# A change to a kernel

A Trainium2 kernel in Tile. Each change is traced through the code before it is run; then its result is given, and at the end why.

## The inputs

From the reference program:

~~~python
D_MODEL = 2048
BATCH = 1
SEQ = 512
DEPTH = 1
CTX_LEN = 256
GRID_W = 64
N_MIXERS = 2
N_HEADS = 16
HEAD_DIM = D_MODEL // N_HEADS
WIN_ROWS = 8
WIN_COLS = 16
Q_COLS = 16
K_COLS = Q_COLS + WIN_COLS
POOL_WINDOWS = (2, 4, 8, 16)
N_POOL_GROUPS = len(POOL_WINDOWS)
POOL_GROUP = D_MODEL // N_POOL_GROUPS
D_FF = -(-8 * D_MODEL // (3 * 256)) * 256
N_ADA = 6
LN_EPS = 1e-5
DN_ALPHA = (2 * DEPTH) ** 0.25
DN_BETA = (8 * DEPTH) ** -0.25
N_NA_LAYERS = len([i for i in range(DEPTH) if i % N_MIXERS == 0])
N_POOL_LAYERS = DEPTH - N_NA_LAYERS
kernel_name = "hybrid_natten_pool_deepnorm_dit"
_drawn_inputs = setup_inputs
def setup_inputs(seed: int = 0) -> dict:
    key = jax.random.key(seed)
    ks = jax.random.split(key, 20)
    f32 = jnp.float32
    def nrm(k, shape, s):
        return jax.random.normal(k, shape, f32) * s
    v_scale = jnp.concatenate([jnp.ones((2 * D_MODEL,), f32), jnp.full((D_MODEL,), DN_BETA, f32)])
    return {
        "x": nrm(ks[0], (BATCH, SEQ, D_MODEL), 1.0),
        "c": nrm(ks[1], (BATCH, D_MODEL), 1.0),
        "ctx": nrm(ks[2], (BATCH, CTX_LEN, D_MODEL), 1.0),
        "c_ctx": nrm(ks[3], (D_MODEL,), 1.0),
        "ada_w": nrm(ks[4], (DEPTH, D_MODEL, N_ADA * D_MODEL), 0.5 * D_MODEL ** -0.5),
        "ada_b": nrm(ks[5], (DEPTH, N_ADA * D_MODEL), 0.02),
        "ln_mix_g": 1.0 + nrm(ks[6], (DEPTH, D_MODEL), 0.02),
        "ln_mix_b": nrm(ks[7], (DEPTH, D_MODEL), 0.02),
        "ln_ffn_g": 1.0 + nrm(ks[8], (DEPTH, D_MODEL), 0.02),
        "ln_ffn_b": nrm(ks[9], (DEPTH, D_MODEL), 0.02),
        "na_w_qkv": nrm(ks[10], (N_NA_LAYERS, D_MODEL, 3 * D_MODEL), D_MODEL ** -0.5) * v_scale,
        "na_w_o": nrm(ks[11], (N_NA_LAYERS, D_MODEL, D_MODEL), DN_BETA * D_MODEL ** -0.5),
        "na_rpb": nrm(ks[12], (N_NA_LAYERS, N_HEADS, 2 * WIN_ROWS - 1, 2 * WIN_COLS - 1), 0.1),
        "pool_w": nrm(ks[13], (N_POOL_LAYERS, N_POOL_GROUPS, POOL_GROUP, POOL_GROUP), DN_BETA * POOL_GROUP ** -0.5),
        "pool_scale": 1.0 + nrm(ks[14], (N_POOL_LAYERS, D_MODEL), 0.05),
        "ffn_w_in": nrm(ks[15], (DEPTH, D_MODEL, 2 * D_FF), D_MODEL ** -0.5),
        "ffn_w_out": nrm(ks[16], (DEPTH, D_FF, D_MODEL), DN_BETA * D_FF ** -0.5),
    }
def setup_inputs(seed=0):
    import zlib
    import numpy as np
    out = dict(_drawn_inputs(seed))
    spreads = {}
    factors = {'ctx': 7.255,
     'c_ctx': 3.069,
     'ada_b': 6.55,
     'ln_mix_g': 2.779,
     'ln_mix_b': 2.808,
     'ln_ffn_g': 23.764,
     'ln_ffn_b': 22.959,
     'na_rpb': 200.0}
    for name, (base, spread) in spreads.items():
        noise = np.random.default_rng([zlib.crc32(name.encode()), seed]).standard_normal(out[name].shape)
        drawn = base * np.exp(spread * noise) if base else spread * noise
        out[name] = __import__('jax').numpy.asarray(drawn.astype(out[name].dtype))
    for name, factor in factors.items():
        out[name] = (out[name] * factor).astype(out[name].dtype)
    return out
~~~

## The kernel

This version passes the check below. Parts that the changes do not touch are left out, as marked.

~~~python
from contextlib import ExitStack
import numpy as np
import concourse.bass as bass
import concourse.tile as tile
from concourse import mybir
from concourse.masks import make_identity
F32 = mybir.dt.float32
F32R = mybir.dt.float32r
AF = mybir.ActivationFunctionType
ALU = mybir.AluOpType
AX = mybir.AxisListType
PSUM = bass.MemoryType.PSUM
DRAM = bass.MemoryType.DRAM
P = 128
D = 2048
KT = D // P
T = 512
# ... lines 18 to 23 left out
ALPHA = 2.0 ** 0.25
# ... lines 25 to 27 left out
RP = 48
RPLEN = 15 * RP + 16
U = 1024
HT = T // 2
F0 = 3
PARTS = ((0, 8), (8, 7), (15, 7))
RAWBUFS = {"wraw": None, "r11": 2, "r22": 2, "r21": 1, "r12": 1}
GROUPS = {0: (0, 1), 1: (0, 1, 2), 2: (1, 2, 3), 3: (2, 3)}
MOFF = {0: (384, 256), 1: (0, 384), 2: (0, 384), 3: (640, 256)}
def build(tc, ins, out):
    nc = tc.nc
    with ExitStack() as top:
        base = top.enter_context(tc.tile_pool(name="base", bufs=1))
        wp = top.enter_context(tc.tile_pool(name="wp", bufs=3))
        dp = top.enter_context(tc.tile_pool(name="dp", bufs=1, space=DRAM))
        psp = top.enter_context(tc.tile_pool(name="psp", bufs=1, space=PSUM))
        def bank(i, name):
            return psp.tile([P, T], F32, tag=f"b{i}", name=name)
        turn = {"mm": 0, "all": 0}
# ... lines 47 to 49 left out
        def any_bank(name):
            turn["all"] += 1
            return bank((turn["all"] - 1) % 8, name)
        act_hi = [None] * KT
        act_lo = [None] * KT
        ablk = [None] * 4
        def new_act(k, n):
            if k % 4 == 0:
                ablk[k // 4] = base.tile([P, 4, 2, T], F32R, tag=f"a{k // 4}", name=f"a{k // 4}_{n}")
            act_hi[k], act_lo[k] = (ablk[k // 4][:, k % 4, i] for i in range(2))
            return act_hi[k], act_lo[k]
        def split(hi, lo, src):
            nc.scalar.copy(hi, src)
            nc.vector.tensor_tensor(out=lo, in0=src, in1=hi.bitcast(F32), op=ALU.subtract)
        def mm(ps, a, b, start, stop):
            nc.tensor.matmul(ps, a, b, start=start, stop=stop, skip_group_check=True)
        def mm3(ps, ah, al, bh, bl, start, stop):
            mm(ps, ah, bh, start, False)
            mm(ps, ah, bl, False, False)
            mm(ps, al, bh, False, stop)
        rp = [None]
        rtags = [["wraw"], 0]
        def raw_tile(name, tag=None):
            if tag is None:
                tag = rtags[0][rtags[1] % len(rtags[0])]
                rtags[1] += 1
            return rp[0].tile([P, U], F32, tag=tag, name=f"wr_{name}", bufs=RAWBUFS.get(tag))
        def pieces(raw, name, n=U):
            hi = wp.tile([P, U], F32R, tag="whi", name=f"wh_{name}")
# ... lines 79 to 81 left out
        def unit(src, name, n=U):
            raw = raw_tile(name)
            nc.sync.dma_start(raw[:, :n], src)
            return pieces(raw, name, n)
# ... lines 86 to 95 left out
        ones = base.tile([P, P], F32, name="ones")
        nc.gpsimd.memset(ones, 1.0 / D)
        eps_t = base.tile([P, 1], F32, name="eps_t")
        nc.gpsimd.memset(eps_t, EPS)
        eps_sq = base.tile([P, 1], F32, name="eps_sq")
# ... lines 101 to 126 left out
        with ExitStack() as ph1:
# ... lines 128 to 131 left out
                return [pa.tile([P, T], F32R, tag=f"q{i}", name=f"q{h}_{i}", bufs=2) for i in "hl"]
            def new_k(h):
                return [pa.tile([P, T + C], F32R, tag=f"k{i}", name=f"k{h}_{i}", bufs=2) for i in "hl"]
            def new_v(hp):
                return [[pa.tile([P, 2 * P], F32R, tag=f"v{t}{i}", name=f"v{hp}_{t}{i}") for i in "hl"]
                        for t in range(6)]
# ... lines 138 to 191 left out
            with tc.tile_pool(name="p0", bufs=6) as p0:
# ... lines 193 to 218 left out
            def attn(h, q, k, v):
# ... lines 220 to 275 left out
                def pvm(i):
                    t = order[i]
                    th, tl, o, n = st["t", i]
                    if i == 0:
                        st["o"] = bank(7, f"o{h}")
                    mm3(st["o"][:, o:o + n], v[t][0][:, vs], v[t][1][:, vs], th[:, :n], tl[:, :n], i == 0, i == 5)
                def step(i):
                    if i < 6:
                        trans(i)
# ... lines 285 to 297 stand in the diff
                pend.extend(steps)
                rate[0], rate[1] = len(pend) / points, 0.0
            def pop():
# ... lines 301 to 359 left out
            for hp in range(1, NH // 2):
# ... lines 361 to 366 left out
                for i in range(2):
                    h = hp * 2 + i
                    q, k = new_q(h), new_k(h)
                    q_block(h, q)
                    ada_more(1)
                    k_block(h, k)
# ... lines 373 to 379 stand in the diff
                orw = orws[h // 2][:, h % 2 * T:h % 2 * T + T]
                nc.sync.dma_start(orw, oT[h])
                split(*new_act(h, "o"), orw)
            def wo_half(n, ps, u, hl=None, ks=range(8)):
                hi, lo = hl or unit(ins["w_o"][n, :, u * U:(u + 1) * U], f"o{n}_{u}")
                for kk in ks:
                    kt = u * 8 + kk
                    s_ = slice(kk * P, (kk + 1) * P)
                    mm3(ps, hi[:, s_], lo[:, s_], act_hi[kt], act_lo[kt], kt == 0, kt == KT - 1)
                    if kk % 2:
                        pop()
                return hi, lo
# ... lines 392 to 394 left out
            ys = [mm_bank(f"y{n}") for n in range(3)]
            for n in range(3):
                wo_half(n, ys[n], 0)
                if n == 0:
                    for h in range(8, NH - 1):
                        o_load(h)
            u1 = [wo_half(n, ys[n], 1, None, range(7)) for n in range(3)]
# ... lines 402 to 407 stand in the diff
            rp[0] = ph2.enter_context(tc.tile_pool(name="p2r", bufs=1))
            rtags[:] = [["r11", "r22", "r21", "r12"], 0]
            cst = p2.tile([P, 64], F32, name="cst")
            g1c, sh2, sc2p, g2c = (ada[:, 16 * i:16 * i + 16] for i in range(4))
            mg, mb, fg, fb = (pv[:, 64 + 16 * i:80 + 16 * i] for i in range(4))
            ag, ab, gg, gb = (cst[:, 16 * i:16 * i + 16] for i in range(4))
            nc.vector.tensor_scalar_mul(ag, mg, ALPHA)
            nc.vector.tensor_scalar_mul(ab, mb, ALPHA)
            nc.vector.tensor_tensor(out=gg, in0=mg, in1=sc2p, op=ALU.mult)
            nc.vector.tensor_tensor(out=gb, in0=mb, in1=sc2p, op=ALU.mult)
            nc.vector.tensor_tensor(out=gb, in0=gb, in1=sh2, op=ALU.add)
# ... lines 419 to 512 stand in the diff
                    if tag[0] == "a":
                        self.cuts = [(0, h, base.tile([P, 8, 2, HT], F32R, tag=tag, name=f"{s}_{name}"))]
                    else:
                        self.cuts = [(0, 7, px.tile([P, 7, 2, HT], F32R, tag=tag, name=f"{s}_{name}"))]
                        if h == 8:
                            self.cuts.append((7, 8, px.tile([P, 1, 2, HT], F32R, tag=f"{tag}k", name=f"{s}k_{name}")))
                def __call__(self, k, i):
                    for k0, k1, t in self.cuts:
                        if k < k1:
                            return t[:, k - k0, i]
                def fill(self, a, b, src):
# ... lines 524 to 533 stand in the diff
                if f % 2 == 0:
                    hid[q] = [cu_new(2 * q % 8 + i, f"h{q}_{i}").rearrange("p (c t) -> p c t", t=HT) for i in range(2)]
                return hid[q][0][:, f % 2 * 2:f % 2 * 2 + 2].rearrange("p c t -> p (c t)")
            def h_done(f):
# ... lines 538 to 544 left out
                for n, src in (("B11", b[:, 0]), ("B21", b[:, 2]), ("B22", b[:, 3]), ("T3", t[:, 0]), ("T2", t[:, 1]),
                               ("T1", t[:, 2]), ("T4", t[:, 3])):
                    nc.gpsimd.dma_start(setD[n][q], src)
            def glu(f, pg, pu):
                sg = h_tile(f)
# ... lines 550 to 619 stand in the diff
                def sub(self, out, a, b, op=ALU.subtract):
                    n = self.h * P
                    nc.vector.tensor_tensor(out=self.r[out][:, :n], in0=self.r[a][:, :n], in1=self.r[b][:, :n], op=op)
                def prep(self, p):
                    if p == "P4":
                        self.sub("21", "11", "21")
                    src = {"P1": "11", "P4": "22", "P7": "21", "P2": "12", "P6": "22", "P3": "12", "P5": "11"}[p]
# ... lines 627 to 633 left out
                def mul(self, p, mid=None):
# ... lines 635 to 647 left out
                def post(self, p):
                    b0, b1, b2 = self.ps
# ... lines 650 to 656 left out
                    elif p == "P5":
                        e = self.e
                        nc.vector.tensor_tensor(out=e[:, 0:2], in0=b1.rearrange("p (c t) -> p c t", t=HT),
                                                in1=e[:, 2:3].broadcast_to([P, 2, HT]), op=ALU.add)
                        nc.vector.tensor_tensor(out=e[:, 2], in0=b1[:, HA], in1=e[:, 1], op=ALU.add)
# ... lines 662 to 738 stand in the diff
                def square(self, n, cs):
                    sq = raw_tile(f"sqe{n}{cs.start}", "r11")[:, :HT]
                    nc.scalar.activation(sq, self.tile(n, cs), AF.Square)
# ... lines 742 to 753 stand in the diff
                    mm(ps[:, HA], ones, self.tile(n, cs), False, True)
# ... lines 755 to 767 stand in the diff
                def pair2(self, ap):
                    return ap.rearrange("p (n t) -> p n t", n=1).broadcast_to([P, 2, HT])
                def centre_pe(self, cs):
                    nmu = self.st[cs.start][3]
# ... lines 772 to 783 left out
                def recip(self, cs):
                    nc.vector.reciprocal(self.st[cs.start][2], self.st[cs.start][1])
                def apply(self, j, cs):
                    rs = self.st[cs.start][2]
                    src = self.two(j, cs)
                    if j in PEJ:
                        src = self.st[cs.start, j].rearrange("p (n t) -> p n t", n=2)
# ... lines 791 to 795 left out
                def mul(self, p):
                    Pair.mul(self, p, self.mid if p == "P5" else None)
                def mid(self):
                    self.sums0(HA)
                    self.sums1(1, HA, self.sqa)
                    self.var(HA)
# ... lines 802 to 808 stand in the diff
                    elif p == "P4":
                        self.acc(1, 0, b2[:, HB])
# ... lines 811 to 823 stand in the diff
                        self.acc(1, 1, b0[:, HB])
                        self.acc(0, 1, b0[:, HB])
                    elif p == "P5":
                        self.acc(1, 1, b1[:, HA])
# ... lines 828 to 841 stand in the diff
                        self.apply(j, HA)
                    self.var(HB)
                    for j in sb[3:]:
                        self.centre(j, HA)
# ... lines 846 to 850 left out
                    for j in sb[:3]:
                        self.centre(j, HB)
                        self.apply(j, HB)
                    for j in PEJ:
                        self.apply(j, HB)
# ... lines 856 to 867 stand in the diff
                    self.f0, self.h = PARTS[part]
                    self.cuts = ((0, 4), (4, self.h))
                def load(self):
                    self.z = {}
                    for i, p in enumerate(ORDER):
                        x = MOVES[p]
                        for c, (k0, k1) in enumerate(self.cuts):
                            t = cu_new((2 * i + c) % 8, f"z{self.part}_{x}{c}")[:, :(k1 - k0) * HT]
                            nc.sync.dma_start(k256(t), setD[x][self.f0 + k0:self.f0 + k1].rearrange("k p t -> p k t"))
                            self.z[x, c] = t
                        yield p
                def after(self, p):
# ... lines 880 to 886 stand in the diff
            pairs = [p for st in stages for p in st]
            ends = {}
            at = 0
# ... lines 890 to 924 stand in the diff
    for j, (off, n) in ((1, MOFF[1]), (0, MOFF[0]), (3, MOFF[3])):
        c = j * BAND + q
        ws = np.clip(c - 8, 0, COLS - 16)
        for d, g in enumerate(GROUPS[j]):
# ... lines 929 to 932 left out
def _lay(inp):
# ... lines 934 to 958 left out
    order = [2 * f + i for f0, h in PARTS for i in range(2) for f in range(f0, f0 + h)]
# ... lines 960 to 964 left out
    return r
def kernel(**inputs):
# ... lines 967 to 973 stand in the diff
    with tile.TileContext(nc) as tc:
        build(tc, aps, out)
# ... lines 976 to 979 left out
~~~

## The check

Each version is built for the chip and then run in the instruction-level simulator with its race detector on. The run must end, and the outputs must be finite and agree with the reference within bounds. A version can fail by a data race, a semaphore race, a deadlock, NaN or inf, wrong values, a read of memory that it has not written, or a refusal by the build. The simulator fills memory that was never written with NaN and refuses most reads of bytes that still belong to an earlier tile. Tile gives a tile its slot at its first write; tiles of one tag take their slots in the order in which the code first writes them, while other ready work may be reordered; a deadlock over slots is found when the kernel is built.

## Change 1, to the kernel above

~~~diff
--- before.py
+++ after.py
@@ -285,13 +285,15 @@
                     if i > 0:
                         pvm(i - 1)
                     if i == 6 and h == NH - 1:
-                        split(*new_act(h, "o"), st["o"])
+                        nc.vector.tensor_copy(orws[h // 2][:, T:], st["o"])
+                        split(*new_act(h, "o"), orws[h // 2][:, T:])
                     elif i == 6:
                         ob = stage(f"ob{h}")
                         nc.vector.tensor_copy(ob, st["o"])
                         nc.gpsimd.dma_start(oT[h], ob)
                 return ([lambda j=j: score(j) for j in range(NB)]
                         + [lambda i=i: step(i) for i in range(7)])
+            orws = {}
             pend = []
             rate = [0.0, 0.0]
             def enqueue(steps, points):
@@ -373,7 +375,6 @@
                     ada_more(2)
                     flush()
                     enqueue(attn(h, q, k, v), 16 if i == 0 else 24)
-            orws = {}
             def o_load(h):
                 if h % 2 == 0:
                     orws[h // 2] = cu_tile(h // 2, F32, f"orw{h // 2}")
@@ -402,6 +403,9 @@
             flush()
             for n in range(3):
                 wo_half(n, ys[n], 1, u1[n], [7])
+            ys.append(bank(3, "y3"))
+            for u in range(2):
+                wo_half(3, ys[3], u)
             ada_more(64)
         with ExitStack() as ph2:
             p2 = ph2.enter_context(tc.tile_pool(name="p2", bufs=1))
@@ -419,94 +423,46 @@
             HA, HB, FULL = slice(0, HT), slice(HT, T), slice(0, T)
             def y_tile(shape, name):
                 return p2.tile(shape, F32, tag="y", name=name, bufs=2)
-            def sqrt_set(name):
-                d = p2.tile([P, 1], F32, tag="sqd", name=name)
-                nc.scalar.activation(d, eps_t, AF.Sqrt)
-            class Norm:
-                def __init__(self, name, temps, sq):
+            class Rows:
+                def __init__(self, name, pool, tags):
                     self.n = name
-                    self.a1, self.a2, self.sh, self.mu, self.rs = temps
-                    self.sq = sq
-                def add(self, n, u, cs=FULL, eng=None):
-                    eng = eng or nc.vector
-                    if n == 0:
+                    self.sh = pool.tile([P, 1, T], F32, tag=tags[0], name=f"sh{name}")
+                    self.a1, self.a2 = (pool.tile([P, T], F32, tag=t, name=f"{t}{name}") for t in tags[1:])
+                def shift(self, y):
+                    yn = y.rearrange("p (n t) -> p n t", n=2)
+                    nc.vector.tensor_tensor(out=yn, in0=yn, in1=self.sh.broadcast_to([P, 2, T]), op=ALU.subtract)
+                def add(self, j, y, dma):
+                    if j == 0:
                         ps = any_bank(f"s{self.n}")
-                        mm(ps, ones, u, True, True)
-                        nc.scalar.mul(self.sh, ps, float(KT))
-                    uc, a1, a2 = u[:, cs], self.a1[:, cs], self.a2[:, cs]
-                    nc.vector.tensor_tensor(out=uc, in0=uc, in1=self.sh[:, cs], op=ALU.subtract)
-                    if n == 0:
-                        nc.vector.tensor_copy(a1, uc)
-                        nc.scalar.activation(a2, uc, AF.Square)
-                        return
-                    sq = self.sq(f"sq{self.n}{n}_{cs.start}")[:, cs]
-                    nc.scalar.activation(sq, uc, AF.Square)
-                    if n < KT - 1:
-                        nc.vector.tensor_tensor(out=a1, in0=a1, in1=uc, op=ALU.add)
-                        eng.tensor_tensor(out=a2, in0=a2, in1=sq, op=ALU.add)
-                        return
-                    ps = any_bank(f"m{self.n}{cs.start}")
-                    mm(ps[:, HA], ones, a1, True, False)
-                    mm(ps[:, HA], ones, uc, False, True)
-                    mm(ps[:, HB], ones, a2, True, False)
-                    mm(ps[:, HB], ones, sq, False, True)
-                    m, e = ps[:, HA], ps[:, HB]
-                    mu, rs = self.mu[:, cs], self.rs[:, cs]
-                    t = self.sq(f"vt{self.n}{cs.start}")[:, cs]
-                    nc.scalar.activation(t, m, AF.Square)
-                    nc.vector.tensor_copy(mu, m)
-                    nc.vector.tensor_tensor(out=t, in0=e, in1=t, op=ALU.subtract)
-                    nc.vector.tensor_scalar_max(t, t, 0.0)
-                    nc.scalar.activation(t, t, AF.Sqrt, bias=eps_t)
-                    nc.vector.reciprocal(rs, t)
-                def apply(self, u, cs, eng):
-                    eng.tensor_tensor(out=u[:, cs], in0=u[:, cs], in1=self.mu[:, cs], op=ALU.subtract)
-                    eng.tensor_tensor(out=u[:, cs], in0=u[:, cs], in1=self.rs[:, cs], op=ALU.mult)
+                        mm(ps, ones, y[:, :T], True, True)
+                        nc.scalar.mul(self.sh[:, 0], ps, float(KT))
+                    self.shift(y)
+                    sq = y_tile([P, 2 * T], f"sq{self.n}{j}")
+                    nc.scalar.activation(sq, y, AF.Square)
+                    for a, src in ((self.a1, y), (self.a2, sq)):
+                        b = (src[:, :T], src[:, T:])
+                        if j == 0:
+                            nc.vector.tensor_tensor(out=a, in0=b[0], in1=b[1], op=ALU.add)
+                        else:
+                            for i in range(2):
+                                if dma:
+                                    nc.gpsimd.dma_start(a, b[i], accum_op=ALU.add)
+                                else:
+                                    nc.vector.tensor_tensor(out=a, in0=a, in1=b[i], op=ALU.add)
             cu = {}
             def cu_new(j, name):
                 cu[j] = cu_tile(j, F32, name)
                 return cu[j]
-            us = []
-            for j in range(KT // 2):
-                t = cu_new(j, f"u{j}")
-                us += [t[:, :T], t[:, T:]]
-            turn["all"] = 3
+            turn["all"] = 4
             xacc = dp.tile([KT, P, T], F32, name="xacc")
             setD = {x: dp.tile([FT // 2, P, HT], F32, name=f"set{x}")
                     for x in ("B11", "B21", "B22", "T3", "T2", "T1", "T4")}
-            mr = y_tile([P, 2, T], "mr")
+            px = ph2.enter_context(tc.tile_pool(name="px", bufs=1))
             pln = ExitStack()
             pl = pln.enter_context(tc.tile_pool(name="pl", bufs=1))
-            ln1 = Norm("A", [pl.tile([P, T], F32, name=f"lnA{i}") for i in range(3)] + [mr[:, 0], mr[:, 1]],
-                       lambda name: pl.tile([P, T], F32, tag="sq", name=name, bufs=2))
-            def wo_evac(n, ps, cs=FULL):
-                if cs.start == 0:
-                    nc.sync.dma_start(us[n], ins["xT"][n])
-                    nc.scalar.mul(us[n], us[n], ALPHA)
-                u = us[n][:, cs]
-                nc.vector.scalar_tensor_tensor(out=u, in0=ps, scalar=g1c[:, n:n + 1], in1=u,
-                                               op0=ALU.mult, op1=ALU.add)
-                ln1.add(n, us[n], cs)
-            for n in range(KT - 1):
-                if n < 3:
-                    ps = ys[n]
-                else:
-                    ps = any_bank(f"y{n}")
-                    wo_half(n, ps, 0)
-                    wo_half(n, ps, 1)
-                wo_evac(n, ps)
-            sqrt_set("sqA")
-            hl = [unit(ins["w_o"][KT - 1, :, u * U:(u + 1) * U], f"o{KT - 1}_{u}") for u in range(2)]
-            for cs in (HA, HB):
-                ps = any_bank(f"y{KT - 1}_{cs.start}")[:, HA]
-                for kt in range(KT):
-                    hi, lo = hl[kt // 8]
-                    s_ = slice(kt % 8 * P, kt % 8 * P + P)
-                    mm3(ps, hi[:, s_], lo[:, s_], act_hi[kt][:, cs], act_lo[kt][:, cs], kt == 0, kt == KT - 1)
-                wo_evac(KT - 1, ps, cs)
-            pln.close()
-            px = ph2.enter_context(tc.tile_pool(name="px", bufs=1))
             STAG = {"B11": "a0", "B21": "a1", "T2": "a2", "T4": "a3", "T3": "x0", "B22": "x1", "T1": "x2"}
+            def k256(ap):
+                return ap.rearrange("p (k t) -> p k t", t=HT)
             class Set:
                 def __init__(self, s, name, h=8):
                     tag = STAG[s]
@@ -524,10 +480,12 @@
                     for k0, k1, t in self.cuts:
                         lo, hi = max(a, k0), min(b, k1)
                         if lo < hi:
-                            split(t[:, lo - k0:hi - k0, 0], t[:, lo - k0:hi - k0, 1],
-                                  k256(src)[:, lo - a:hi - a])
-            def k256(ap):
-                return ap.rearrange("p (k t) -> p k t", t=HT)
+                            split(t[:, lo - k0:hi - k0, 0], t[:, lo - k0:hi - k0, 1], src[:, lo - a:hi - a])
+            class OldSet:
+                def __init__(self, r, cs):
+                    self.cuts = [(4 * i, 4 * i + 4, t[:, :, :, cs]) for i, t in enumerate(oblk[2 * r:2 * r + 2])]
+                __call__, fill = Set.__call__, Set.fill
+            oblk = list(ablk)
             hid = {}
             def h_tile(f):
                 q = f // 2
@@ -550,70 +508,17 @@
                 nc.scalar.activation(sg, pg, AF.Silu)
                 nc.vector.tensor_tensor(out=sg, in0=pu, in1=sg, op=ALU.mult)
                 h_done(f)
-            sets = {s: Set(s, "x") for s in ("B11", "B21", "B22", "T3", "T2", "T1")}
-            sets["B12"] = Set("T4", "x12")
-            fps = [any_bank(f"f0_{i}") for i in range(2 * F0)]
-            w1, zs = {}, {}
-            def x1_half(i, k, cs):
-                u, b = us[k], 0 if cs.start == 0 else 1
-                ln1.apply(u, cs, nc.vector)
-                kk, r = k % 8, k // 8
-                if b == 0:
-                    rtags[:] = [["r21", "r12"], i]
-                    w1[k] = unit(ins["w1"][k], f"w1{k}", 2 * F0 * P)
-                    if r == 0:
-                        zs[kk] = rp[0].tile([P, 4, HT], F32, tag="r11", name=f"z{kk}", bufs=2)
-                z = zs[kk][:, 2 * r + b]
-                if b == 0:
-                    nc.vector.tensor_scalar(out=z, in0=u[:, cs], scalar1=gg[:, k:k + 1], scalar2=gb[:, k:k + 1],
-                                            op0=ALU.mult, op1=ALU.add)
-                else:
-                    nc.scalar.activation(z, u[:, cs], AF.Identity, scale=gg[:, k:k + 1], bias=gb[:, k:k + 1])
-                st = sets[f"B{r + 1}{b + 1}"]
-                split(st(kk, 0), st(kk, 1), z)
-                if b == 1:
-                    nc.scalar.activation(u, u, AF.Identity, scale=ag[:, k:k + 1], bias=ab[:, k:k + 1])
-                    nc.gpsimd.dma_start(xacc[k], u)
-                hi, lo = w1[k]
-                for c in range(2 * F0):
-                    s_ = slice(c * P, (c + 1) * P)
-                    mm3(fps[c][:, cs], hi[:, s_], lo[:, s_], st(kk, 0), st(kk, 1),
-                        i == 0 and b == 0, i == KT - 1)
-            def x1_sums(kk):
-                z = zs[kk]
-                for s, d, a, b, op in (("T3", 1, 3, 1, ALU.subtract), ("T2", 0, 1, 0, ALU.add),
-                                       ("T1", 3, 3, 0, ALU.subtract)):
-                    nc.vector.tensor_tensor(out=z[:, d], in0=z[:, a], in1=z[:, b], op=op)
-                    split(sets[s](kk, 0), sets[s](kk, 1), z[:, d])
-            t4 = []
-            def x1_t4(h):
-                ks = slice(4 * h, 4 * h + 4)
-                a, b = cu_new(h, f"t4a{h}"), cu_new(4 + h, f"t4b{h}")
-                for i, t in enumerate((a, b)):
-                    nc.vector.tensor_tensor(out=k256(t), in0=sets["B21"].cuts[0][2][:, ks, i].bitcast(F32),
-                                            in1=sets["T2"].cuts[0][2][:, ks, i].bitcast(F32), op=ALU.subtract)
-                nc.vector.tensor_tensor(out=a, in0=a, in1=b, op=ALU.add)
-                t4.append((ks, a))
-            kseq = [k + 8 * r for k in range(8) for r in range(2)]
-            x1_half(0, kseq[0], HA)
-            for i, k in enumerate(kseq):
-                if i + 1 < KT:
-                    x1_half(i + 1, kseq[i + 1], HA)
-                x1_half(i, k, HB)
-                if i % 2:
-                    x1_sums(i // 2)
-                if i == 11:
-                    x1_t4(0)
-            x1_t4(1)
             ORDER = ("P1", "P4", "P7", "P2", "P6", "P3", "P5")
             MOVES = {"P1": "B11", "P4": "T4", "P7": "T3", "P2": "B21", "P6": "T2", "P3": "B22", "P5": "T1"}
             class Pair:
                 order = ORDER
-                def __init__(self, name, srcs, h, evac):
-                    self.n, self.srcs, self.h, self.evac = name, srcs, h, evac
+                def __init__(self, name, srcs, h, evac, pre=None):
+                    self.n, self.srcs, self.h, self.evac, self.pre = name, srcs, h, evac, pre
                     self.w = {}
                 def load(self):
                     self.r = {}
+                    if self.pre:
+                        self.pre(self)
                     for b in ("11", "22", "21", "12"):
                         self.r[b] = raw_tile(f"{self.n}_{b}", f"r{b}")
                         nc.sync.dma_start(self.r[b][:, :self.h * P], self.srcs[b])
@@ -662,77 +567,16 @@
                         ew = e.rearrange("p c t -> p (c t)")[:, :T]
                         nc.vector.tensor_tensor(out=ew, in0=b2, in1=ew, op=ALU.add)
                         self.evac(self, 1, None, e)
-            def in_evac(f):
-                def evac(self, stage, c11, e):
-                    if stage == 0:
-                        self.sg = h_tile(f)
-                        nc.scalar.activation(self.sg[:, HA], c11, AF.Silu)
-                        return
-                    nc.scalar.activation(self.sg[:, HB], e[:, 0], AF.Silu)
-                    nc.vector.tensor_tensor(out=self.sg, in0=e[:, 1:3].rearrange("p c t -> p (c t)"), in1=self.sg,
-                                            op=ALU.mult)
-                    h_done(f)
-                return evac
-            def in_pair(f):
-                w = ins["w_in"]
-                return Pair(f"f{f}", {f"{i + 1}{j + 1}": w[i, f, :, j * U:(j + 1) * U]
-                                      for i in range(2) for j in range(2)}, 8, in_evac(f))
-            ln2 = {}
-            def ln2_shift(y):
-                yn = y.rearrange("p (n t) -> p n t", n=2)
-                nc.vector.tensor_tensor(out=yn, in0=yn, in1=ln2["sh"].broadcast_to([P, 2, T]), op=ALU.subtract)
-            def ln2_add(j):
-                y = cu[j]
-                if j == 0:
-                    ln2["sh"] = px.tile([P, 1, T], F32, tag="x0k", name="ln2sh")
-                    ln2["a1"], ln2["a2"] = (px.tile([P, T], F32, tag=f"x{i}k", name=f"ln2a{i}") for i in (1, 2))
-                    ps = any_bank("ln2s")
-                    mm(ps, ones, y[:, :T], True, True)
-                    nc.scalar.mul(ln2["sh"][:, 0], ps, float(KT))
-                ln2_shift(y)
-                sq = y_tile([P, 2 * T], f"sq{j}")
-                nc.scalar.activation(sq, y, AF.Square)
-                for a, src in ((ln2["a1"], y), (ln2["a2"], sq)):
-                    b = (src[:, :T], src[:, T:])
-                    if j == 0:
-                        nc.vector.tensor_tensor(out=a, in0=b[0], in1=b[1], op=ALU.add)
-                    else:
-                        for i in range(2):
-                            if j < KT // 2 - 2:
-                                nc.gpsimd.dma_start(a, b[i], accum_op=ALU.add)
-                            else:
-                                nc.vector.tensor_tensor(out=a, in0=a, in1=b[i], op=ALU.add)
-            def out_evac(part, j):
-                last = part == len(PARTS) - 1
-                def evac(self, stage, c11, e):
-                    g = [g2c[:, 2 * j + i:2 * j + i + 1] for i in range(2)]
-                    xa = xacc[2 * j:2 * j + 2].rearrange("n p t -> p n t")
-                    if stage == 0:
-                        self.y = cu_new(j, f"o{j}") if last else y_tile([P, 2 * T], f"y{part}_{j}")
-                        nc.scalar.activation(self.y[:, HA], c11, AF.Identity, scale=g[0])
-                        if last and j > 0:
-                            ln2_add(j - 1)
-                        return
-                    y = self.y
-                    yn = y.rearrange("p (n t) -> p n t", n=2)
-                    nc.scalar.activation(y[:, HB], e[:, 0], AF.Identity, scale=g[0])
-                    nc.scalar.activation(y[:, T:], e[:, 1:3].rearrange("p c t -> p (c t)"), AF.Identity, scale=g[1])
-                    if last:
-                        nc.gpsimd.dma_start(yn, xa, accum_op=ALU.add)
-                    else:
-                        nc.gpsimd.dma_start(xa, yn, accum_op=ALU.add)
-                return evac
             PEJ = (1, 3, 5)
             class EndPair(Pair):
                 order = ("P1", "P4", "P7", "P2", "P6", "P5", "P3")
-                def load(self):
-                    Pair.load(self)
-                    self.y = cu_new(KT // 2 - 1, "oend")
-                    nc.sync.dma_start(self.y.rearrange("p (n t) -> p n t", n=2), xacc[KT - 2:].rearrange("n p t -> p n t"))
+                def __init__(self, name, srcs, h, gate, fill, rows, prev, stat, fin):
+                    Pair.__init__(self, name, srcs, h, None, fill)
+                    self.gate, self.rows_of, self.prev, self.stat, self.fin = gate, rows, prev, stat, fin
                     self.st = {}
                 def acc(self, n, h, ps):
                     o = self.y[:, n * T + h * HT:n * T + (h + 1) * HT]
-                    nc.vector.scalar_tensor_tensor(out=o, in0=ps, scalar=g2c[:, KT - 2 + n:KT - 1 + n], in1=o,
+                    nc.vector.scalar_tensor_tensor(out=o, in0=ps, scalar=self.gate[:, KT - 2 + n:KT - 1 + n], in1=o,
                                                    op0=ALU.mult, op1=ALU.add)
                 def tile(self, n, cs):
                     return self.y[:, n * T + cs.start:n * T + cs.stop]
@@ -742,12 +586,12 @@
                     return sq
                 def fold(self, n, cs):
                     sq = self.square(n, cs)
-                    for a, src in ((ln2["a1"], self.tile(n, cs)), (ln2["a2"], sq)):
+                    for a, src in ((self.rows.a1, self.tile(n, cs)), (self.rows.a2, sq)):
                         nc.vector.tensor_tensor(out=a[:, cs], in0=a[:, cs], in1=src, op=ALU.add)
                 def sums0(self, cs):
                     ps = any_bank(f"m{cs.start}")
-                    mm(ps[:, HA], ones, ln2["a1"][:, cs], True, False)
-                    mm(ps[:, HB], ones, ln2["a2"][:, cs], False, False)
+                    mm(ps[:, HA], ones, self.rows.a1[:, cs], True, False)
+                    mm(ps[:, HB], ones, self.rows.a2[:, cs], False, False)
                     self.st[cs.start] = [ps]
                 def sums1(self, n, cs, sq):
                     ps = self.st[cs.start][0]
@@ -755,13 +599,13 @@
                     mm(ps[:, HB], ones, sq, False, True)
                 def var(self, cs):
                     ps = self.st[cs.start][0]
-                    r = raw_tile(f"st{cs.start}", "r22")
+                    r = self.stat(f"st{self.n}{cs.start}")
                     t, rs, nmu = r[:, 0:HT], r[:, HT:2 * HT], r[:, 2 * HT:3 * HT]
                     nc.scalar.activation(t, ps[:, HA], AF.Square)
                     nc.scalar.mul(nmu, ps[:, HA], -float(KT))
                     nc.vector.tensor_tensor(out=t, in0=ps[:, HB], in1=t, op=ALU.subtract)
                     nc.vector.tensor_scalar_max(t, t, 0.0)
-                    nc.scalar.activation(t, t, AF.Sqrt, bias=ln2["eps"])
+                    nc.scalar.activation(t, t, AF.Sqrt, bias=self.eps)
                     self.st[cs.start] += [t, rs, nmu]
                 def two(self, j, cs):
                     return cu[j].rearrange("p (n t) -> p n t", n=2)[:, :, cs]
@@ -802,7 +646,8 @@
                 def post(self, p):
                     b0, b1, b2 = self.ps
                     if p == "P1":
-                        ln2_shift(self.y)
+                        self.rows = self.rows_of()
+                        self.rows.shift(self.y)
                         self.acc(0, 1, b0[:, HA])
                         self.acc(1, 0, b0[:, HA])
                         self.acc(1, 1, b0[:, HA])
@@ -811,13 +656,12 @@
                     elif p == "P7":
                         self.acc(1, 0, b1[:, HB])
                         self.acc(1, 1, b1[:, HB])
-                        ln2_add(KT // 2 - 2)
+                        self.prev()
                     elif p == "P2":
                         self.acc(0, 0, b0[:, HA])
                         self.fold(0, HA)
-                        eps = p2.tile([P, 1], F32, tag="sqd", name="eps2")
-                        nc.scalar.activation(eps, eps_sq, AF.Sqrt)
-                        ln2["eps"] = eps
+                        self.eps = p2.tile([P, 1], F32, tag="sqd", name=f"eps{self.n}")
+                        nc.scalar.activation(self.eps, eps_sq, AF.Sqrt)
                     elif p == "P6":
                         self.acc(1, 0, b0[:, HB])
                         self.sqa = self.square(1, HA)
@@ -828,14 +672,13 @@
                         self.acc(0, 1, b1[:, HA])
                         self.fold(1, HB)
                     else:
-                        self.finish(b2[:, HA])
-                def finish(self, p3):
+                        self.sums0(HB)
+                        self.recip(HA)
+                        self.acc(0, 1, b2[:, HA])
+                        self.sums1(0, HB, self.square(0, HB))
+                        self.fin(self)
+                def finish(self):
                     sb = [j for j in range(KT // 2) if j not in PEJ]
-                    self.sums0(HB)
-                    self.recip(HA)
-                    self.acc(0, 1, p3)
-                    sq = self.square(0, HB)
-                    self.sums1(0, HB, sq)
                     self.centre_pe(HA)
                     for j in sb[:3]:
                         self.centre(j, HA)
@@ -856,12 +699,195 @@
                     for j in sb[3:]:
                         self.centre(j, HB)
                         self.apply(j, HB)
+            def run(items_of, ends, mid=None):
+                items = [(i, p) for i in range(len(items_of)) for p in items_of[i].order]
+                def prep(x):
+                    if x < len(items):
+                        i, p = items[x]
+                        items_of[i].prep(p)
+                items_of[0].load()
+                prep(0)
+                prep(1)
+                if mid:
+                    mid()
+                for x, (i, p) in enumerate(items):
+                    if p == "P4" and i + 1 < len(items_of):
+                        items_of[i + 1].load()
+                    if i in ends:
+                        if p == ORDER[0]:
+                            zload = ends[i].load()
+                            for _ in range(3):
+                                next(zload)
+                        else:
+                            next(zload, None)
+                    prep(x + 2)
+                    items_of[i].mul(p)
+                    items_of[i].post(p)
+                    if i in ends:
+                        ends[i].after(p)
+            sets = {"B11": OldSet(0, HA), "B21": OldSet(1, HA), "B22": OldSet(1, HB), "T1": OldSet(0, HB),
+                    "T4": Set("T3", "wo"), "T3": Set("B22", "wo"), "T2": Set("T1", "wo")}
+            zo = []
+            for q in range(4):
+                v = [orws[q + 4 * (i // 2)].rearrange("p (n t) -> p n t", n=2)[:, :, (HA, HB)[i % 2]] for i in range(4)]
+                for d, a, b, op in ((1, 3, 1, ALU.subtract), (0, 1, 0, ALU.add), (2, 2, 0, ALU.subtract),
+                                    (3, 3, 0, ALU.subtract)):
+                    nc.vector.tensor_tensor(out=v[d], in0=v[a], in1=v[b], op=op)
+                zo.append(v)
+                sets["T4"].fill(2 * q, 2 * q + 2, v[2])
+            for x, d in (("T3", 1), ("T2", 0), ("T1", 3)):
+                for q in range(4):
+                    sets[x].fill(2 * q, 2 * q + 2, zo[q][d])
+            n1 = Rows("A", pl, ("lnA0", "lnA1", "lnA2"))
+            def x_rows(j):
+                y = cu_new(j, f"u{j}")
+                nc.sync.dma_start(y.rearrange("p (n t) -> p n t", n=2), ins["xT"][2 * j:2 * j + 2].rearrange("n p t -> p n t"))
+                nc.scalar.mul(y, y, ALPHA)
+                return y
+            def gated(out, ps, n):
+                nc.vector.scalar_tensor_tensor(out=out, in0=ps, scalar=g1c[:, n:n + 1], in1=out, op0=ALU.mult,
+                                               op1=ALU.add)
+            for j in range(2):
+                y = x_rows(j)
+                for i in range(2):
+                    gated(y[:, i * T:(i + 1) * T], ys[2 * j + i], 2 * j + i)
+                n1.add(j, y, False)
+            def wo_evac(j):
+                def evac(self, stage, c11, e):
+                    y = self.y
+                    if stage == 0:
+                        gated(y[:, HA], c11, 2 * j)
+                        if j > 2:
+                            n1.add(j - 1, cu[j - 1], True)
+                        return
+                    gated(y[:, HB], e[:, 0], 2 * j)
+                    gated(y[:, T:], e[:, 1:3].rearrange("p c t -> p (c t)"), 2 * j + 1)
+                return evac
+            def wo_pair(j):
+                srcs = {f"{i + 1}{k + 1}": ins["w_o"][2 * j + i, :, k * U:(k + 1) * U] for i in range(2) for k in range(2)}
+                def pre(self):
+                    self.y = x_rows(j)
+                if j < KT // 2 - 1:
+                    return Pair(f"y{j}", srcs, 8, wo_evac(j), pre)
+                return EndPair(f"y{j}", srcs, 8, g1c, pre, lambda: n1, lambda: n1.add(j - 1, cu[j - 1], False),
+                               lambda name: y_tile([P, 2 * T], name), lambda self: None)
+            wop = [wo_pair(j) for j in range(2, KT // 2)]
+            run(wop, {})
+            ln1 = wop[-1]
+            ln1.var(HB)
+            ln1.recip(HB)
+            sets.update({s: Set(s, "x") for s in ("B11", "B21", "B22", "T3", "T2", "T1")})
+            sets["B12"] = Set("T4", "x12")
+            fps = [any_bank(f"f0_{i}") for i in range(2 * F0)]
+            w1, zs = {}, {}
+            def x1_unit(i, q, r, cs):
+                b = 0 if cs.start == 0 else 1
+                y = cu[4 * r + q]
+                u = y.rearrange("p (n t) -> p n t", n=2)[:, :, cs]
+                m, rs = ln1.st[cs.start][0][:, HA], ln1.st[cs.start][2]
+                nc.vector.tensor_tensor(out=u, in0=u, in1=ln1.pair2(m), op=ALU.subtract)
+                nc.vector.tensor_tensor(out=u, in0=u, in1=ln1.pair2(rs), op=ALU.mult)
+                ks = [8 * r + 2 * q + n for n in range(2)]
+                if b == 0:
+                    for k in ks:
+                        rtags[:] = [["r21", "r12"], k]
+                        w1[k] = unit(ins["w1"][k], f"w1{k}", 2 * F0 * P)
+                    if r == 0:
+                        zs[q] = [rp[0].tile([P, 2, 2, HT], F32, tag=("r22", "r11")[q % 2], name=f"z{q}_{c}", bufs=2)
+                                 for c in range(2)]
+                z = zs[q][b][:, r]
+                for n, k in enumerate(ks):
+                    nc.scalar.activation(z[:, n], u[:, n], AF.Identity, scale=gg[:, k:k + 1], bias=gb[:, k:k + 1])
+                st = sets[f"B{r + 1}{b + 1}"]
+                st.fill(2 * q, 2 * q + 2, z)
+                if b == 1:
+                    for n, k in enumerate(ks):
+                        yn = y[:, n * T:(n + 1) * T]
+                        nc.scalar.activation(yn, yn, AF.Identity, scale=ag[:, k:k + 1], bias=ab[:, k:k + 1])
+                    nc.gpsimd.dma_start(xacc[ks[0]:ks[0] + 2].rearrange("n p t -> p n t"),
+                                        y.rearrange("p (n t) -> p n t", n=2))
+                for n, k in enumerate(ks):
+                    hi, lo = w1[k]
+                    for c in range(2 * F0):
+                        s_ = slice(c * P, (c + 1) * P)
+                        mm3(fps[c][:, cs], hi[:, s_], lo[:, s_], st(2 * q + n, 0), st(2 * q + n, 1),
+                            i == 0 and b == 0 and n == 0, i == KT // 2 - 1 and n == 1)
+            def x1_sums(q):
+                z = [zs[q][i % 2][:, i // 2] for i in range(4)]
+                for s, d, a, b, op in (("T3", 1, 3, 1, ALU.subtract), ("T2", 0, 1, 0, ALU.add),
+                                       ("T1", 3, 3, 0, ALU.subtract)):
+                    nc.vector.tensor_tensor(out=z[d], in0=z[a], in1=z[b], op=op)
+                    sets[s].fill(2 * q, 2 * q + 2, z[d])
+            t4 = [None, None]
+            def x1_t4(q):
+                if q % 2 == 0:
+                    t4[q // 2] = cu_new(q // 2, f"t4{q // 2}")
+                o = k256(t4[q // 2])[:, q % 2 * 2:q % 2 * 2 + 2]
+                nc.vector.tensor_tensor(out=o, in0=zs[q][0][:, 1], in1=zs[q][0][:, 0], op=ALU.subtract)
+            useq = [(q, r) for q in range(4) for r in range(2)]
+            x1_unit(0, *useq[0], HA)
+            for i, (q, r) in enumerate(useq):
+                if i + 1 < len(useq):
+                    x1_unit(i + 1, *useq[i + 1], HA)
+                x1_unit(i, q, r, HB)
+                if r:
+                    x1_sums(q)
+                if i >= 2 and i % 2 == 0:
+                    x1_t4(q - 1)
+            x1_t4(3)
+            pln.close()
+            def in_evac(f):
+                def evac(self, stage, c11, e):
+                    if stage == 0:
+                        self.sg = h_tile(f)
+                        nc.scalar.activation(self.sg[:, HA], c11, AF.Silu)
+                        return
+                    nc.scalar.activation(self.sg[:, HB], e[:, 0], AF.Silu)
+                    nc.vector.tensor_tensor(out=self.sg, in0=e[:, 1:3].rearrange("p c t -> p (c t)"), in1=self.sg,
+                                            op=ALU.mult)
+                    h_done(f)
+                return evac
+            def in_pair(f):
+                w = ins["w_in"]
+                return Pair(f"f{f}", {f"{i + 1}{j + 1}": w[i, f, :, j * U:(j + 1) * U]
+                                      for i in range(2) for j in range(2)}, 8, in_evac(f))
+            n2 = []
+            def out_evac(part, j):
+                last = part == len(PARTS) - 1
+                def evac(self, stage, c11, e):
+                    g = [g2c[:, 2 * j + i:2 * j + i + 1] for i in range(2)]
+                    xa = xacc[2 * j:2 * j + 2].rearrange("n p t -> p n t")
+                    if stage == 0:
+                        self.y = cu_new(j, f"o{j}") if last else y_tile([P, 2 * T], f"y{part}_{j}")
+                        nc.scalar.activation(self.y[:, HA], c11, AF.Identity, scale=g[0])
+                        if last and j > 0:
+                            if j == 1:
+                                n2.append(Rows("B", px, ("x0k", "x1k", "x2k")))
+                            n2[0].add(j - 1, cu[j - 1], j > 1)
+                        return
+                    y = self.y
+                    yn = y.rearrange("p (n t) -> p n t", n=2)
+                    nc.scalar.activation(y[:, HB], e[:, 0], AF.Identity, scale=g[0])
+                    nc.scalar.activation(y[:, T:], e[:, 1:3].rearrange("p c t -> p (c t)"), AF.Identity, scale=g[1])
+                    if last:
+                        nc.gpsimd.dma_start(yn, xa, accum_op=ALU.add)
+                    else:
+                        nc.gpsimd.dma_start(xa, yn, accum_op=ALU.add)
+                return evac
             def out_pair(part, j):
                 f0, h = PARTS[part]
                 w = ins["w_out"]
-                end = part == len(PARTS) - 1 and j == KT // 2 - 1
-                return (EndPair if end else Pair)(f"g{part}_{j}", {f"{i + 1}{k + 1}": w[2 * j + i, :, (2 * f0 + k * h) * P:(2 * f0 + (k + 1) * h) * P]
-                                             for i in range(2) for k in range(2)}, h, out_evac(part, j))
+                srcs = {f"{i + 1}{k + 1}": w[2 * j + i, :, (2 * f0 + k * h) * P:(2 * f0 + (k + 1) * h) * P]
+                        for i in range(2) for k in range(2)}
+                if part < len(PARTS) - 1 or j < KT // 2 - 1:
+                    return Pair(f"g{part}_{j}", srcs, h, out_evac(part, j))
+                def pre(self):
+                    self.y = cu_new(j, "oend")
+                    nc.sync.dma_start(self.y.rearrange("p (n t) -> p n t", n=2), xacc[2 * j:].rearrange("n p t -> p n t"))
+                def fin(self):
+                    self.finish()
+                return EndPair(f"g{part}_{j}", srcs, h, g2c, pre, lambda: n2[0],
+                               lambda: n2[0].add(j - 1, cu[j - 1], False), lambda name: raw_tile(name, "r22"), fin)
             class Sets:
                 def __init__(self, part):
                     self.part = part
@@ -880,7 +906,7 @@
                     x = MOVES[p]
                     st = Set(x, f"p{self.part}", self.h)
                     for c, (k0, k1) in enumerate(self.cuts):
-                        st.fill(k0, k1, self.z[x, c])
+                        st.fill(k0, k1, k256(self.z[x, c]))
                     sets[x] = st
             stages = [[in_pair(f) for f in range(F0, FT)]]
             stages += [[out_pair(part, j) for j in range(KT // 2)] for part in range(len(PARTS))]
@@ -890,35 +916,13 @@
             for part, st in enumerate(stages[:-1]):
                 at += len(st)
                 ends[at - 1] = Sets(part)
-            items = [(i, p) for i in range(len(pairs)) for p in pairs[i].order]
-            def prep(x):
-                if x < len(items):
-                    i, p = items[x]
-                    pairs[i].prep(p)
-            pairs[0].load()
-            prep(0)
-            prep(1)
-            sets["T4"] = Set("T4", "x")
-            for ks, a in t4:
-                sets["T4"].fill(ks.start, ks.stop, a)
-            for f in range(F0):
-                glu(f, fps[2 * f], fps[2 * f + 1])
-            for x, (i, p) in enumerate(items):
-                if p == "P4":
-                    if i + 1 < len(pairs):
-                        pairs[i + 1].load()
-                if i in ends:
-                    if p == ORDER[0]:
-                        zload = ends[i].load()
-                        for _ in range(3):
-                            next(zload)
-                    else:
-                        next(zload, None)
-                prep(x + 2)
-                pairs[i].mul(p)
-                pairs[i].post(p)
-                if i in ends:
-                    ends[i].after(p)
+            def first():
+                sets["T4"] = Set("T4", "x")
+                for i, t in enumerate(t4):
+                    sets["T4"].fill(4 * i, 4 * i + 4, k256(t))
+                for f in range(F0):
+                    glu(f, fps[2 * f], fps[2 * f + 1])
+            run(pairs, ends, first)
 def _mask():
     q = np.arange(P) % BAND
     m = np.full((P, 896), NEG, np.float32)
@@ -967,7 +971,7 @@
     import concourse.bacc as bacc
     from concourse.bass_utils import run_bass_kernel_spmd
     arrays = _lay(inputs)
-    nc = bacc.Bacc("TRN2", target_bir_lowering=False, num_devices=1)
+    nc = bacc.Bacc("TRN2", target_bir_lowering=False, num_devices=1, dynamic_dma_scratch_size=8192)
     aps = {k: nc.dram_tensor(k, v.shape, mybir.dt.from_np(v.dtype), kind="ExternalInput").ap()
            for k, v in arrays.items()}
     out = nc.dram_tensor("out", (KT, P, T), F32, kind="ExternalOutput").ap()
~~~

### Trace

1. Hunks, in order.
 - Attention step 6 for head 15: copies `st["o"]` into `orws[7][:, T:]` and splits from there. `orws` moves up.
 - After `flush()`: `bank(3, "y3")` and two `wo_half(3, ...)` calls, so ys hold banks 0 to 3.
 - `Norm` becomes `Rows` (pool tags lnA0..2, or x0k..x2k). `turn["all"]` starts at 4. `px` opens before `pl`.
 - `Set.fill` takes a 3-D source. `OldSet` views the four `a` blocks. `oblk` is added.
 - The old `x1_*` code is removed. `Pair` gains `pre`; `EndPair` gains gate, rows, stat and fin.
 - `run` replaces the item loop. The w_o product for row pairs 2..7 becomes seven-product pairs over `wo` sets.
 - `x1_unit` works on two k rows at once: tags whi, r21, r12, r22, r11, banks of `fps`.
 - `kernel` passes `dynamic_dma_scratch_size=8192`.

2. Head 15. Is `orws[7]` there before the copy? `o_load(14)` creates it after `wo_half(0, ys[0], 0)`. The printed pops are 4 + 4 + 4 for u=0, then 3 × 3 = 9, so 21, with `flush()` last. Step 6 is the final step, so it runs after `o_load(14)`. The left half comes from `o_load`'s DMA, the right half from this copy. Closed.

3. y3 in bank 3. Do `ada_more`'s banks meet it? If `ada_more(64)` wrote bank 3 it would wait on y3, whose reader `gated` needs `g1c` from `ada`. The body of `ada_more` is left out, so this stays undecided and carries no weight.

4. `wo` sets. For q=0, v0..v3 are B11, B12, B21, B22 of rows 0 and 1. In turn: v1 = B22-B12 (T3), v0 = T3+B11 (T2), v2 = B21-T2 (T4), v3 = B22-T2 (T1). The removed `x1_t4` also took B21 minus T2, and `x1_sums` used the same three ops. T1 overwrites the HB half of blocks a0 and a1, the old B12. Its earlier readers are the ys matmuls, traced before, and `MOVES` has no B12. `x_rows(j)` takes cu slot j only after all the fills have read `orws`. Values agree.

5. Rows A. Pairs 0 and 1 are added directly, 2..5 by accumulate DMA (j = 3..6 call `j - 1`), 6 by `prev`, and 7 by `fold` and `sums1`. All eight are counted. `gated` reads at most one PSUM input on the Vector engine, which the Trainium skill's PSUM page allows.

6. Banks of the means. `m` is read from PSUM in every `x1_unit`. Does `fps` want its bank? `sums0(HA)`, `sums0(HB)` and six `fps` make eight `any_bank` calls. They are distinct if `Pair.mul` takes no bank between the first two. Its lines are left out, but `post` has used b0, b1 and b2 by P7, before P5's `mid`. No collision shows.

7. y tag (bufs=2). `var(HA)` and `var(HB)` hold both slots through the x1 phase. The next `y_tile` comes in `out_evac`, later. Closed.

8. Space. The old `pl` (6 KiB + 4 KiB) closed before `px` opened. Now `pl` is 3 × 2048 = 6144 bytes beside `px`, and the scratch argument gives back 16384 - 8192 = 8192. The peak falls by 2048 bytes if the scratch was the usual 16 KiB. The largest new gpsimd DMA, `xacc[ks[0]:ks[0] + 2]`, has the shape of the existing xacc accumulates.

9. z tiles. q=0 takes both r22 slots, q=1 both r11. q=2 is first written at trip i=3, after `x1_t4(0)` at i=2. q=3 comes at i=5, after `x1_t4(1)` at i=4. Closed. t4 in cu 0 and 1 is read by the T4 fill before `glu` takes those slots.

10. Weight slots in `x1_unit`. `wp` is `tile_pool(name="wp", bufs=3)`, and `hi = wp.tile([P, U], F32R, tag="whi", ...)` gives no bufs of its own, so whi has three slots. How many pieces live at once?
 - `x1_unit(0, 0, 0, HA)`: `for k in ks` loads k=0 and 1, slots 0 and 1.
 - Trip i=0 first calls `x1_unit(1, 0, 1, HA)`, which loads k=8 (slot 2) and k=9 (a fourth tile).
 - Only then does `x1_unit(0, 0, 0, HB)` run, whose `hi, lo = w1[k]` reads k=0 and 1 again.
 So k=9's whi must wait for `w1[0]`, whose last reader is the HB matmul of unit 0. Four live tiles meet three slots. The removed code loaded one k per half, two live. `u1` held three, and `prep(x + 2)` also points to three.

11. Can the scheduler run unit 0's HB matmuls first and free slot 0? Its z, set fill and y columns do not need k=9, so data alone permits it. The outputs do not: `fps[c][:, cs]` places HA and HB in one bank of one tile, and both units write all six `fps`. Dependencies are kept by bank, and two TensorE writes to a bank keep queue order. The kernel itself needs this: only `i == 0 and b == 0 and n == 0` starts, and the PSUM page of the Trainium skill says such a start clears the bits of the whole 2 KiB bank, so the HB writes must follow it. Unit 1's HA matmul with k=9 into `fps[0]` therefore precedes unit 0's HB matmul into `fps[0]`.

12. The cycle: whi of k=9 waits for release of `w1[0]`; that waits for unit 0's HB matmuls; those stand behind unit 1's HA matmuls with k=9 in the same bank; those need whi of k=9. The slot is short on every schedule, and slots are given at build time. A middle trip repeats it: at i=3, units 3 and 4 would hold k = 10, 11, 4, 5. The last trip, i=7, loads nothing new, but it is never reached.

13. After the finding: `in_pair`, `out_pair`, `run` with `first` as `mid`, and n2 (`j > 1` matching the old DMA choice for 1..5) preserve the old order. No earlier fault shows in the printed lines.

14. Ranking: the whi cycle is met when slots are assigned, ahead of any simulated value. The bank of `ada_more` is unseen and does not count. What could spare the kernel is only the absence of order between the two halves of an `fps` bank. The forecast is a deadlock over slots of tag whi, found by the build.

Verdict before the run: it deadlocks (chance of passing: 10 in 100).

### Result

The version deadlocked.

~~~text
DeadlockException: Deadlock detected!
Tile wr_w13_11273 (needed by I-11274, InstDMACopy from kernel.py::84) is waiting for a slot of tag 'r12' of pool 'p2r' (bufs=1); all of that tag's slots are held by wr_w19_11174.
Tile wh_w19_11176 (needed by I-11178, InstTensorCopy from kernel.py::62) is waiting for a slot of tag 'whi' of pool 'wp' (bufs=3); all of that tag's slots are held by wh_w10_11114, wh_w11_11120, wh_w18_11170.
Tile wr_w110_11377 (needed by I-11378, InstDMACopy from kernel.py::84) is waiting for a slot of tag 'r21' of pool 'p2r' (bufs=1); all of that tag's slots are held by wr_w12_11267.
Tile T4_x_11977 (needed by I-11978, InstTensorCopy from kernel.py::62) is waiting for a slot of tag 'a3' of pool 'base' (bufs=1); all of that tag's slots are held by T4_x12_11103.
Tile wr_f5_22_12270 (needed by I-12271, InstDMACopy from kernel.py::524) is waiting for a slot of tag 'r22' of pool 'p2r' (bufs=2); all of that tag's slots are held by wr_f3_22_11961, wr_f4_22_12038.
Tile wr_f5_11_12268 (needed by I-12269, InstDMACopy from kernel.py::524) is waiting for a slot of tag 'r11' of pool 'p2r' (bufs=2); all of that tag's slots are held by wr_f3_11_11959, wr_f4_11_12036.
If the tiles on a line above must be live at the same time, raise bufs= for their tag or give some of them another tag.
  line 978, in kernel: with tile.TileContext(nc) as tc:
~~~

## Trying a fix

Steps 10 to 12 found it: the second line's wh_w19 is k=9, and holders wh_w10, wh_w11, wh_w18 are k=0, 1, 8 in whi's three slots. The repair must trace an HB matmul group between the two HA loads.

~~~diff
--- before.py
+++ after.py
@@ -790,7 +790,4 @@
                 ks = [8 * r + 2 * q + n for n in range(2)]
                 if b == 0:
-                    for k in ks:
-                        rtags[:] = [["r21", "r12"], k]
-                        w1[k] = unit(ins["w1"][k], f"w1{k}", 2 * F0 * P)
                     if r == 0:
                         zs[q] = [rp[0].tile([P, 2, 2, HT], F32, tag=("r22", "r11")[q % 2], name=f"z{q}_{c}", bufs=2)
@@ -807,10 +804,16 @@
                     nc.gpsimd.dma_start(xacc[ks[0]:ks[0] + 2].rearrange("n p t -> p n t"),
                                         y.rearrange("p (n t) -> p n t", n=2))
-                for n, k in enumerate(ks):
-                    hi, lo = w1[k]
-                    for c in range(2 * F0):
-                        s_ = slice(c * P, (c + 1) * P)
-                        mm3(fps[c][:, cs], hi[:, s_], lo[:, s_], st(2 * q + n, 0), st(2 * q + n, 1),
-                            i == 0 and b == 0 and n == 0, i == KT // 2 - 1 and n == 1)
+            def x1_mm(i, q, r, cs, n):
+                b = 0 if cs.start == 0 else 1
+                k = 8 * r + 2 * q + n
+                if b == 0:
+                    rtags[:] = [["r21", "r12"], k]
+                    w1[k] = unit(ins["w1"][k], f"w1{k}", 2 * F0 * P)
+                st = sets[f"B{r + 1}{b + 1}"]
+                hi, lo = w1[k]
+                for c in range(2 * F0):
+                    s_ = slice(c * P, (c + 1) * P)
+                    mm3(fps[c][:, cs], hi[:, s_], lo[:, s_], st(2 * q + n, 0), st(2 * q + n, 1),
+                        i == 0 and b == 0 and n == 0, i == KT // 2 - 1 and n == 1)
             def x1_sums(q):
                 z = [zs[q][i % 2][:, i // 2] for i in range(4)]
@@ -827,8 +830,14 @@
             useq = [(q, r) for q in range(4) for r in range(2)]
             x1_unit(0, *useq[0], HA)
+            for n in range(2):
+                x1_mm(0, *useq[0], HA, n)
             for i, (q, r) in enumerate(useq):
                 if i + 1 < len(useq):
                     x1_unit(i + 1, *useq[i + 1], HA)
                 x1_unit(i, q, r, HB)
+                for n in range(2):
+                    if i + 1 < len(useq):
+                        x1_mm(i + 1, *useq[i + 1], HA, n)
+                    x1_mm(i, q, r, HB, n)
                 if r:
                     x1_sums(q)
~~~

Unit 0 holds k=0 and 1, k=8 takes the third whi slot, and the HB matmuls of k=0 then free one for k=9. Every later trip also peaks at three. The first start still precedes all other fps writes, and no tile grows. The other lines of the message hang on these matmuls. A fault that the build had not reached, such as values or a race in the new w_o pairs, is the remaining risk. Chance of passing: 73 in 100.

The patched version passed the check.

The run confirms that this order of loads and matmuls fits the three slots; the patched version was not run on a chip. It cures the fault, keeping the two-row units and their lookahead, but the second HA load now waits for an HB group.

"The repair must trace" is too strong: tracing `x1_unit(i, q, r, HB)` before the next HA unit would keep only two live. "Every later trip also peaks at three" is false for i=7, which loads nothing and holds two.

## Why change 1 failed

The rule, from the message and the code: tiles of one tag that are live together may not exceed its slots. Before the change, `x1_half` loaded one k per HA call with a lookahead of one, so two were live. The message does not print the closing edge; it is the bank order of step 11, which keeps the HB matmuls of a unit behind the HA matmuls traced before them.

On a chip. The build stops while the instructions are being ordered, so no program exists and nothing reaches a chip.

The trace in hindsight. Step 13 is false in one detail: it says `out_pair` preserves the old order, but the last pair's `pre` now loads `self.y` before the four weight loads, where the old `EndPair.load` called `Pair.load(self)` first; the patch does not touch this, so it is not the fault. Steps 10 to 12 decided it and hold, though the bank edge of step 11 is not named in the message. Step 3 left `ada_more`'s banks open, step 6 rested on the left-out `Pair.mul`, step 2 on a pop count with lines left out, and step 8 on the usual scratch size. The patched version keeps those lines, so none of them is a fault that the check finds. The trace named no second fault.

To carry over. When a software-pipelined loop is widened to load more tiles per unit, count the tiles of the tag alive from first load to last reader across the lookahead, and compare that with `bufs` where bank order, or any other dependency, stops the readers from moving earlier.
